# A change to a kernel

A Trainium2 kernel in raw Bass. Each change is traced through the code before it is run; then its result is given, and at the end why.

## The inputs

From the reference program:

~~~python
D_MODEL = 1024
BATCH = 1
SEQ = 256
DEPTH = 2
N_EVEN = (DEPTH + 1) // 2
N_ODD = DEPTH // 2
DN_ALPHA = (2.0 * DEPTH) ** 0.25
DN_BETA = (8.0 * DEPTH) ** -0.25
LN_EPS = 1e-5
NEG = -1e30
Q_BLOCK = 128
GM_WIDTH = D_MODEL // 2
GM_GROUPS = 4
GM_GROUP_DIM = GM_WIDTH // GM_GROUPS
GM_CHUNK = 128
MLA_HEADS = 8
MLA_NOPE = 64
MLA_ROPE = 32
MLA_V = 64
MLA_Q_RANK = D_MODEL // 4
MLA_KV_RANK = D_MODEL // 8
ROPE_BASE = 10000.0
AB_IN = 2 * GM_WIDTH + MLA_Q_RANK + MLA_KV_RANK + MLA_ROPE
AB_MIX = GM_WIDTH + MLA_HEADS * MLA_V
AB_SPLITS = (GM_WIDTH, 2 * GM_WIDTH, 2 * GM_WIDTH + MLA_Q_RANK,
             2 * GM_WIDTH + MLA_Q_RANK + MLA_KV_RANK)
NSA_HEADS = 16
NSA_GROUPS = 2
NSA_HPG = NSA_HEADS // NSA_GROUPS
NSA_DH = 64
NSA_CMP_LEN = 32
NSA_CMP_STRIDE = 16
NSA_CMP_HIDDEN = 256
NSA_SEL_LEN = 64
NSA_TOPK = 8
NSA_SEL_QBLOCK = 64
NSA_WINDOW = 512
NSA_BRANCHES = 3
NSA_KV = NSA_GROUPS * NSA_DH
C_MIX = NSA_HEADS * NSA_DH
NSA_FORCE = 1e4
MOE_GROUPS = 4
def setup_inputs(seed=0):
    out = dict(first_inputs(seed))
    for name, value in second_inputs(seed + 1).items():
        if name != "x":
            out[name + "_2"] = value
    return out
def setup_inputs(seed=0):
    import zlib
    import numpy as np
    out = dict(_drawn_inputs(seed))
    spreads = {}
    factors = {'ab_gm_ln_b': 7.038,
     'ab_mla_q_norm': 5.566,
     'ab_mla_kv_norm': 3.625,
     'c_cmp_pos': 3.972,
     'c_gate_b': 5.108,
     'moe_b_rg': 5.027,
     'moe_b_re': 5.488,
     'norm_mix_2': 7.652,
     'norm_ffn_2': 3.483,
     'attn_q_norm_2': 8.0,
     'attn_k_norm_2': 8.0,
     'moe_b_rg_2': 7.678,
     'moe_b_re_2': 6.547,
     'final_norm_2': 2.834}
    for name, (base, spread) in spreads.items():
        noise = np.random.default_rng([zlib.crc32(name.encode()), seed]).standard_normal(out[name].shape)
        drawn = base * np.exp(spread * noise) if base else spread * noise
        out[name] = __import__('jax').numpy.asarray(drawn.astype(out[name].dtype))
    for name, factor in factors.items():
        out[name] = (out[name] * factor).astype(out[name].dtype)
    return out
~~~

## The kernel

This version passes the check below. Parts that the changes do not touch are left out, as marked.

~~~python
from contextlib import ExitStack
import numpy as np
import concourse.bass as bass
from concourse import mybir
F32 = mybir.dt.float32
I32 = mybir.dt.int32
ALU = mybir.AluOpType
ACT = mybir.ActivationFunctionType
AX = mybir.AxisListType
P = 128
D = 1024
TOK = 256
TT = TOK // P
# ... lines 14 to 20 left out
NE = NG * EPG
CAP = 32
SIDE = P // CAP
ROUNDS = NE // SIDE
MAXPASS = TOK // CAP
START = 1
# ... lines 27 to 30 left out
FN1, FN2 = D // 4, D // 2
ALPHA = (2.0 * 2) ** 0.25
# ... lines 33 to 35 left out
    def __init__(self, kind, layer, fn=0):
        self.kind, self.layer, self.fn = kind, layer, fn
        self.slot0 = 0
        self.moe = 0
# ... lines 40 to 56 left out
def rows_before(moe, g):
    return sum(len(ns) for m in MOD_ROWS for h, ns in MOD_ROWS[m].items() if (m, h) < (moe, g))
class Place:
    def __init__(self, slot, use, after):
        self.slot, self.use, self.after = slot, use, after
def ring_places(plan):
    places = []
    last = {}
    uses = [0] * DEEP
    for ph in plan:
# ... lines 67 to 83 left out
def build_model(nc, a, out, plan):
    at = ring_places(plan)
    with ExitStack() as ctx:
        def sb(name, shape, dt=F32):
            return ctx.enter_context(nc.sbuf_tensor(name, shape, dt))
        def sem(name):
            return ctx.enter_context(nc.semaphore(name))
        ring = sb("ring", [P, RING, SLOT])
        X = sb("X", [P, TT, D])
        XT = sb("XT", [P, KC, TOK])
        HM = sb("HM", [P, TT, D])
        gain = sb("gain", [P, D])
        shift = sb("shift", [P, D])
        mod = sb("mod", [P, 6 * D])
        mod_rows = sb("mod_rows", [P, 512])
        select = sb("select", [P, 16])
        early_rows = sb("early", [P, D])
        raw = sb("raw", [P, 2 * KC])
        rope = sb("rope", [P, TT * 64])
        hgain = sb("hgain", [P, 2, 64])
        work = sb("work", [P, 11248])
        wr = sb("wr", [P, KC, 4 + NE])
# ... lines 106 to 112 stand in the diff
        iota_i = sb("iota_i", [P, CAP], I32)
        thresh = sb("thresh", [P, MAXPASS - 1])
        stat = sb("stat", [P, 64])
        half = sb("half", [P, 64])
        extra_f = sb("extra_f", [P, 4])
        extra_i = sb("extra_i", [1, 4, 2], I32)
        acc = ctx.enter_context(nc.psum_tensor("acc", [P, TT, D], F32))
        pa = ctx.enter_context(nc.psum_tensor("pa", [P, 2, 512], F32))
        pb = ctx.enter_context(nc.psum_tensor("pb", [P, 2, 512], F32))
        x_loaded = sem("x_loaded")
        select_loaded = sem("select_loaded")
        consts = sem("consts")
        full = [sem(f"slot{i}_full") for i in range(DEEP)]
        freed = sem("slot_freed")
        h_ready = sem("h_ready")
# ... lines 128 to 131 left out
        squared = sem("squared")
        x_ready = sem("x_ready")
        tile_squares = sem("tile_squares")
# ... lines 135 to 137 left out
        var_ready = sem("var_ready")
# ... lines 139 to 141 left out
        result_ready = sem("result_ready")
        out_done = sem("out_done")
        phase_done = sem("phase_done")
        S = {}
# ... lines 146 to 149 left out
        class Link:
            def __init__(self, eng, s):
                self.eng, self.s, self.n = eng, s, 0
            def __call__(self, ins):
                self.n += 1
                ins.then_inc(self.s, 1)
                self.eng.wait_ge(self.s, self.n)
# ... lines 157 to 159 left out
        def slot_wait(eng, q):
            eng.wait_ge(full[at[q].slot], FILL * at[q].use)
# ... lines 162 to 184 left out
        def source(ph):
            return X if ph.kind in ("ab", "nsa") or (ph.kind == "moe" and ph.fn == FN1) else HM
# ... lines 187 to 190 left out
        def input_wait(eng, ph, t=TT - 1):
            if ph.h == 0:
                eng.wait_ge(x_loaded, 16)
                eng.wait_ge(consts, CONSTS)
            else:
                eng.wait_ge(h_ready, TT * (ph.h - 1) + t + 1)
        def transpose_tensor(pe, src, ph=None):
# ... lines 198 to 204 left out
        def transpose_scalar(act, n, dst):
            act.wait_ge(xt_ps, 2 * n + 1)
            nc.scalar.copy(dst[:, :, 0:P], by_chunk(pa)).then_inc(xt_ready, 1)
# ... lines 208 to 210 left out
        def gain_pool(pool, n, g, b=None):
            if n:
                pool.wait_ge(ln_used, n)
            if b is None:
                pool.dma_start(gain[:, :], g.partition_broadcast(P)).then_inc(ln_loaded, 32)
                return
            pool.dma_start(gain[:, :], g.partition_broadcast(P)).then_inc(ln_loaded, 16)
            pool.dma_start(shift[:, :], b.partition_broadcast(P)).then_inc(ln_loaded, 16)
# ... lines 219 to 225 left out
        def pow_pool(pool, cols, eps=None, own=None):
            n = served.next()
            if own is None:
                pool.wait_ge(var_ready, varied.next())
            else:
                pool.wait_ge(tile_squares, own)
            x = stat[:, cols]
            if eps is not None:
                nc.gpsimd.tensor_scalar(x, x, eps, None, ALU.add).then_inc(eps_added, 1)
                pool.wait_ge(eps_added, n)
            else:
                pool.sem_inc(eps_added, 1)
            nc.gpsimd.tensor_tensor(x, x, half[:, 0:cols.stop - cols.start], ALU.pow).then_inc(rstd_ready, 1)
        def tile_pows(pool, eps):
            for t in range(TT):
# ... lines 241 to 261 stand in the diff
            dve.sem_inc(ln_used, 1)
        junk = work[:, 0:D]
        def mod_of(i):
            return mod[:, i * D:(i + 1) * D]
        def square_scalar(act, x, col, to=junk, ready=var_ready):
            nc.scalar.activation(to, x, ACT.Square, scale=float(D) ** -0.5, accum_out=stat[:, col:col + 1]).then_inc(squared, 1)
            act.wait_ge(squared, squares.next())
            act.sem_inc(ready, 1)
        def squares_scalar(act, first, to=junk):
# ... lines 271 to 276 stand in the diff
            dve.sem_inc(ln_used, 1)
        def scaled_vector(dve, ln, link, n):
            dve.wait_ge(row_copied, n)
# ... lines 280 to 288 stand in the diff
                to = by_partition(to, FN2)
                halves = [(x[:, h], s[:, h], m[:, h], to[:, h]) for h in range(FN2 // FN1)]
# ... lines 291 to 296 stand in the diff
            last.then_inc(h_ready, 1)
            dve.wait_ge(h_ready, h)
        def gated_vector(dve, link, which, t, n):
            link(nc.vector.tensor_tensor(HM[:, t, :], acc[:, t, :], mod_of(which)[:, :], ALU.mult))
            nc.vector.tensor_tensor(X[:, t, :], X[:, t, :], HM[:, t, :], ALU.add).then_inc(x_ready, 1)
            dve.wait_ge(x_ready, n)
        def mixed_vector(dve, ph, link):
            nxt = plan[ph.i + 1]
            dve.wait_ge(row_copied, ROWS_BY[ph.kind])
# ... lines 306 to 318 left out
        m_yg = XT[:, :, P:TOK]
# ... lines 320 to 326 left out
        lent = [area.take(SLOT), area.take(SLOT), mod[:, 0:SLOT]]
        R = [{n: sem(f"{n}{k}") for n in (
            "p_ready", "pw_ready", "rank_next", "gathered", "xg_copied", "pwt_ps", "pwt_copied", "silu_done", "hh_ready", "ht_ps", "ht_copied", "y_copied", "added")} for k in ("", "_x")]
        xfull = [sem(f"xslot{i}_full") for i in range(XSLOTS)]
# ... lines 331 to 336 stand in the diff
        def moe_names(ph):
            if ph.fn == FN1:
                return a["moe_w_gate"][ph.layer], a["moe_w_up"][ph.layer], a["moe_w_down"][ph.layer]
            return a["moe_w1_2"][ph.layer], a["moe_w3_2"][ph.layer], a["moe_w2_2"][ph.layer]
        def router_pool(pool, ph):
            s = "" if ph.fn == FN1 else "_2"
            if ph.moe:
                pool.wait_ge(assign_ready, ph.moe)
            for lo, hi, n in ((0, NG, "g"), (NG, NG + NE, "e")):
                w = a[f"moe_w_r{n}{s}"][ph.layer]
                for h in range(2):
                    form = "(k p) n -> p k n" if ph.fn == FN1 else "(p k) n -> p k n"
                    pool.dma_start(wr[:, 4 * h:4 * h + 4, lo:hi], w[h * 512:(h + 1) * 512].rearrange(form, p=P)).then_inc(wr_loaded, 16)
                pool.dma_start(br[:, lo:hi], a[f"moe_b_r{n}{s}"][ph.layer].partition_broadcast(P)).then_inc(wr_loaded, 16)
        def next_router_pool(pool, ph):
            if ph.i + 1 < len(plan) and plan[ph.i + 1].kind == "moe":
                router_pool(pool, plan[ph.i + 1])
        def router_tensor(pe, ph):
            src = source(ph)
            for t in range(TT):
                if t:
                    warm_tensor(pe, pb[:, 0, :], 8)
                input_wait(pe, ph, t)
                for k in range(KC):
# ... lines 361 to 373 stand in the diff
            nc.tensor.matmul(pb[:, 0, NE:2 * NE], before[:, :], m_a[:, 1, :], start=True, stop=False)
            nc.tensor.matmul(pb[:, 0, NE:2 * NE], ones[:, :], m_a[:, 0, :], start=False, stop=True)
            nc.tensor.matmul(pb[:, 1, 0:NE], ones[:, :], m_a[:, 0, :], start=True, stop=False)
            nc.tensor.matmul(pb[:, 1, 0:NE], ones[:, :], m_a[:, 1, :], start=False, stop=True).then_inc(ranks_done, 1)
# ... lines 378 to 387 stand in the diff
            nc.scalar.copy(by_partition(HM[:, t, :], FN1), X[:, t, :].rearrange("p (h f r) -> p h f r", h=1, f=P)).then_inc(by_run, 1)
        def router_scalar(act, ph):
# ... lines 390 to 394 left out
        def router_vector(dve, ph, link):
# ... lines 396 to 409 left out
            v.tensor_tensor(m_g[1], lg, bc(gmax.unsqueeze(2), [P, TT, NG]), ALU.subtract).then_inc(rexp_in, 1)
# ... lines 411 to 419 left out
            v.tensor_tensor(dif, l2, l1, ALU.subtract).then_inc(rexp_in, 1)
# ... lines 421 to 437 left out
        def overfull_vector(dve, ph, link):
# ... lines 439 to 444 left out
            dve.sem_inc(extra_ready, 1)
# ... lines 446 to 464 left out
        def round_sync(sp, ph, g, wait_free, fills, slot_of, inc):
            gate, up, down = moe_names(ph)
# ... lines 467 to 525 left out
        def round_tensor(pe, ph, r, t, wait_full, free, slot_of, whole=False, g=None):
# ... lines 527 to 532 left out
            pe.wait_ge(r["p_ready"], t + 1 + START)
            pe.wait_ge(r["y_copied"], 2 * t + START)
# ... lines 535 to 540 left out
            pe.wait_ge(r["pw_ready"], t + 1 + START)
            pe.wait_ge(r["hh_ready"], t + START)
# ... lines 543 to 545 left out
            pe.wait_ge(r["pwt_copied"], t + 1 + START)
            pe.wait_ge(r["ht_copied"], t + START)
            pe.wait_ge(r["xg_copied"], 2 * (t + 1) + START)
# ... lines 549 to 561 left out
            pe.wait_ge(r["hh_ready"], t + 1 + START)
# ... lines 563 to 566 left out
            pe.wait_ge(r["ht_copied"], t + 1 + START)
# ... lines 568 to 571 left out
            for c in range(0 if whole else n_down):
                wait_full(n_up + c)
                held = slot_of(n_up + c).rearrange("p (j f) -> p j f", j=SIDE)
                for h in range(2):
                    for j in range(SIDE):
                        last = nc.tensor.matmul(pa[j * CAP:(j + 1) * CAP, h, :], m_ht[:, c, j * CAP:(j + 1) * CAP],
                                                held[:, j, h * 512:(h + 1) * 512], start=(c == 0), stop=(c == n_down - 1))
                last.then_inc(*free)
            pe.wait_ge(r["y_copied"], 2 * (t + 1) + START)
            for tt in range(TT):
# ... lines 582 to 587 stand in the diff
            act.wait_ge(r["gathered"], t + 1 + START)
            nc.scalar.copy(m_xg[:, 0:4, :], pa[:, 0, :].rearrange("p (k c) -> p k c", c=P)).then_inc(r["xg_copied"], 1)
            if r is R[0]:
                rows_scalar(act, ph, g)
            freed_gate(act)
# ... lines 593 to 600 stand in the diff
            ex = bass.ds(g * SIDE, SIDE)
            shape = [P, TT, SIDE, CAP]
            dve.wait_ge(r["rank_next"], t + START)
            dve.wait_ge(r["gathered"], t + START)
# ... lines 605 to 608 left out
            dve.wait_ge(r["p_ready"], t + 1 + START)
            if r is R[0] and g == 0:
                weights_vector(dve, ph, link)
                overfull_vector(dve, ph, link)
            dve.wait_ge(r["pwt_ps"], t + START)
            v.tensor_tensor(gated, one, bc(m_w[:, :, ex].unsqueeze(3), shape), ALU.mult).then_inc(r["pw_ready"], 1)
            v.tensor_scalar(m_rank[:, :, ex], m_rank[:, :, ex], float(CAP), None, ALU.subtract).then_inc(r["rank_next"], 1)
            dve.wait_ge(r["gathered"], t + 1 + START)
            v.tensor_copy(m_xg[:, 4:8, :], pa[:, 1, :].rearrange("p (k c) -> p k c", c=P)).then_inc(r["xg_copied"], 1)
            dve.wait_ge(r["pwt_ps"], t + 1 + START)
            v.tensor_copy(m_pwt, pb[:, 1, 0:TOK]).then_inc(r["pwt_copied"], 1)
            if r is R[0]:
                rows_vector(dve, ph, link, g)
            dve.wait_ge(r["silu_done"], t + 1 + START)
            freed_up(dve)
# ... lines 624 to 631 stand in the diff
                whole_sync(sp, ph, g)
            sp.wait_ge(extra_ready, ph.moe + 1)
            more = sp.value_load(extra_i[0:1, ph.moe, 0:1], min_val=0, max_val=MAXPASS - 1)
            base = sp.value_load(extra_i[0:1, ph.moe, 1:2], min_val=0, max_val=4 * (MAXPASS - 1))
            unit = UNITS // n
            with sp.If(more > 0):
                sp.wait_ge(freed, ph.slot0 + ROUNDS * n)
                with sp.Fori(0, more) as ps:
                    with sp.Fori(0, ROUNDS) as g:
                        t = (base + ps) * ROUNDS + g
# ... lines 642 to 645 left out
            sp.wait_ge(xfreed, (base + more) * (ROUNDS * UNITS) + CREDIT)
        def moe_tensor(pe, ph):
            n = moe_slots(ph.fn)
            router_tensor(pe, ph)
            for g in range(ROUNDS):
                q = ph.slot0 + g * n
                round_tensor(pe, ph, R[0], g + ROUNDS * ph.moe, lambda i: slot_wait(pe, q + i), (freed, 1),
# ... lines 653 to 655 left out
            base = pe.value_load(extra_i[0:1, ph.moe, 1:2], min_val=0, max_val=4 * (MAXPASS - 1))
            unit = UNITS // n
            with pe.If(more > 0):
                pe.wait_ge(R[0]["y_copied"], 2 * ROUNDS * (ph.moe + 1) + START)
                with pe.Fori(0, more) as ps:
                    with pe.Fori(0, ROUNDS) as g:
                        t = (base + ps) * ROUNDS + g
                        def wait_full(i):
                            pe.wait_ge(xfull[i % XSLOTS], t * (FILL * UNITS // XSLOTS) + 32 * unit * (i // XSLOTS + 1))
                        round_tensor(pe, ph, R[1], t, wait_full, (xfreed, unit), lambda i: ring[:, i % XSLOTS, :])
        def moe_other(eng, ph, body, last=False):
            n = moe_slots(ph.fn)
            up = n - ph.fn // P
            for g in range(ROUNDS):
                body(R[0], g + ROUNDS * ph.moe, g,
# ... lines 671 to 678 stand in the diff
            unit = UNITS // n
            with eng.If(more > 0):
                eng.wait_ge(R[0]["added"], ROUNDS * (ph.moe + 1) + START)
                eng.wait_ge(R[0]["rank_next"], ROUNDS * (ph.moe + 1) + START)
                with eng.Fori(0, more) as ps:
                    with eng.Fori(0, ROUNDS) as g:
                        t = (base + ps) * ROUNDS + g
                        body(R[1], t, g,
                             lambda e: e.wait_ge(xfreed, t * UNITS + (CREDIT + unit * up)),
                             lambda e: e.wait_ge(xfreed, t * UNITS + (CREDIT + unit * up)),
                             lambda e: e.wait_ge(xfreed, t * UNITS + (CREDIT + UNITS)))
            if last:
                eng.wait_ge(R[1]["added"], (base + more) * ROUNDS + START)
# ... lines 692 to 698 stand in the diff
            g.affine_select(out=ident[:, :], in_=ident[:, :], compare_op=ALU.not_equal, fill=1.0, base=0,
                            pattern=[[-1, P]], channel_multiplier=1).then_inc(consts, 1)
            link(g.memset(before[:, :], 1.0))
            g.affine_select(out=before[:, :], in_=before[:, :], compare_op=ALU.is_gt, fill=0.0, base=0,
                            pattern=[[1, P]], channel_multiplier=-1).then_inc(consts, 1)
            link(g.memset(causal[:, :], 0.0))
            g.affine_select(out=causal[:, :], in_=causal[:, :], compare_op=ALU.is_ge, fill=NEG, base=0,
                            pattern=[[-1, P]], channel_multiplier=1).then_inc(consts, 1)
            link(g.iota(iota_i[:, :], pattern=[[1, CAP]], base=1, channel_multiplier=0))
            g.tensor_copy(iota[:, :], iota_i[:, :]).then_inc(consts, 1)
            link(g.tensor_copy(thresh[:, :], iota_i[:, 0:MAXPASS - 1]))
            link(g.tensor_scalar(thresh[:, :], thresh[:, :], float(CAP), None, ALU.mult))
            g.memset(extra_f[:, :], 0.0).then_inc(consts, 1)
# ... lines 712 to 719 left out
        part_copied, row_ps, row_copied = sem("part_copied"), sem("row_ps"), sem("row_copied")
# ... lines 721 to 763 left out
        def block_scalar(act, ph, layer, n, early):
# ... lines 765 to 767 left out
            nc.scalar.copy(d_part(n, early), d_bank).then_inc(part_copied, 1)
# ... lines 769 to 778 left out
        flat_xt = XT[:, 0:4, :].rearrange("p k c -> p (k c)")
        def rows_tensor(pe, ph, g):
# ... lines 781 to 786 left out
            for i, n in enumerate(blocks):
                nc.tensor.matmul(pa[:, i, :], bc(select[:, n:n + 1], [P, P]), mod_rows[:, :], start=True, stop=True).then_inc(row_ps, 1)
        def rows_done(pe, ph, g):
            if g in MOD_ROWS.get(ph.moe, {}):
                pe.wait_ge(row_copied, rows_before(ph.moe, g) + 2)
        def rows_scalar(act, ph, g):
# ... lines 793 to 799 left out
            for i, n in enumerate(blocks):
                act.wait_ge(row_ps, rows_before(ph.moe, g) + i + 1)
                dst = mod[:, n * 512:(n + 1) * 512] if n < MODC else c_mod[:, (n - MODC) * 512:(n - MODC + 1) * 512]
                nc.scalar.copy(dst, pa[:, i, :]).then_inc(row_copied, 1)
# ... lines 804 to 807 left out
            if (ph.moe, g) == (1, 3):
                act.wait_ge(cx_rstd, 2)
                for t in range(TT):
                    nc.scalar.mul(g_cx[:, t, :], g_cx[:, t, :], stat[:, 34 + t:35 + t]).then_inc(cx_normed, 1)
        def rows_vector(dve, ph, link, g):
            v = nc.vector
            if (ph.moe, g) == (1, 2):
                dve.wait_ge(small, ph.small)
                dve.wait_ge(row_copied, 4)
                link(v.scalar_tensor_tensor(c_mod[:, D:], c_mod[:, D:], 1.0, early_rows[:, :], ALU.add, ALU.mult))
            if (ph.moe, g) == (1, 4):
                dve.wait_ge(row_copied, 8)
                link(v.scalar_tensor_tensor(mod_of(1), mod_of(1), 1.0, early_rows[:, :], ALU.add, ALU.mult))
            if ph.moe == 1 and g in (4, 5):
# ... lines 822 to 825 left out
                if t == TT - 1:
                    dve.sem_inc(cx_ready, 1)
# ... lines 828 to 837 left out
        def context_done(pe, ph, g):
            if ph.moe == 1 and g >= ROUNDS - TT:
                pe.wait_ge(cx_copied, g - (ROUNDS - TT) + 1)
        def context_scalar(act, ph, g):
            if ph.moe == 1 and g >= ROUNDS - TT:
                t = g - (ROUNDS - TT)
                act.wait_ge(cx_ps, t + 1)
                nc.scalar.copy(g_hct[:, :, t * P:(t + 1) * P], by_chunk(pa)).then_inc(cx_copied, 1)
# ... lines 846 to 897 left out
        def att_scalar(act, ph, sp):
            n0, n = ph.att0, ph.natt
            for i in range(n + 3):
# ... lines 901 to 919 left out
                if j >= 0 and j % sp["per_pair"] == sp["per_pair"] - 1:
                    act.wait_ge(s_pv, n0 + j + 1)
                    to, heads = sp["out"](j // sp["per_pair"])
# ... lines 923 to 925 left out
        def att_vector(dve, ph, sp):
            n0, n = ph.att0, ph.natt
            v = nc.vector
            for i in range(n + 1):
# ... lines 930 to 944 left out
                if j >= 0:
# ... lines 946 to 949 left out
                    if sp["gate"]:
                        sums = sums.rearrange("p (t u) -> p t u", u=2)
                        v.tensor_tensor(sums, sums, sp["gate"](j), ALU.mult).then_inc(s_gated, 1)
# ... lines 953 to 959 left out
        def out_tensor(pe, ph, q0):
# ... lines 961 to 975 left out
            pe.sem_inc(mix_done, 1)
# ... lines 977 to 1016 left out
        TURN_AT = {5: 0, 6: 1}
# ... lines 1018 to 1031 left out
        def gqa_tensor(pe, ph):
            def w_of(k):
                return slot(ph.slot0 + k // 2)[:, 0:3072].rearrange("p (k c) -> p k c", k=2)[:, k % 2, :]
            pe.wait_ge(R[0]["y_copied"], 2 * ROUNDS * 2 + START)
# ... lines 1036 to 1074 left out
            def extra(pe, i):
# ... lines 1076 to 1079 left out
                if i in TURN_AT:
# ... lines 1081 to 1086 left out
                    for c in range(4):
                        last = nc.tensor.transpose(second_heads(h)[0][:, c, :], HM[:, 1, (4 * h + c) * P:(4 * h + c + 1) * P], ident[:, :])
                    last.then_inc(qt_ps, 1)
            att_tensor(pe, ph, gqa_spec(extra))
            out_tensor(pe, ph, ph.slot_mod + MODC)
        def gqa_scalar(act, ph):
            moe = plan[ph.i - 2]
            for t in range(TT):
                act.wait_ge(h_ready, TT * moe.lnh + t + 1)
                square_scalar(act, X[:, t, :], 32 + t, flat_xt, tile_squares)
            act.wait_ge(kv_done, 1)
            for t in range(TT):
                nc.scalar.copy(g_k[:, 2 + t, :, 0, :], pa[:, t, 0:256].rearrange("p (j e) -> p j e", j=NKV)).then_inc(cx_kv, 1)
                nc.scalar.copy(g_v[:, 2 + t, :], pa[:, t, 256:512]).then_inc(cx_kv, 1)
            transpose_scalar(act, ph.xt, XT)
# ... lines 1102 to 1104 left out
            nc.scalar.copy(HM[:, 0, :], acc[:, 1, :]).then_inc(q_copied, 1)
            act.wait_ge(kt_ps, 1)
            nc.scalar.copy(g_kt[:, 0:2, :], pa[:, :, :]).then_inc(kt_copied, 1)
            nc.scalar.copy(g_kt[:, 2:4, :], pb[:, :, :]).then_inc(kt_copied, 1)
            act.wait_ge(freed, ph.slot0 + 4)
            nc.scalar.activation(g_sq[1], acc[:, 0, :], ACT.Square).then_inc(q_squared, 1)
            nc.scalar.copy(HM[:, 1, :], acc[:, 0, :]).then_inc(q_copied, 1)
            act.wait_ge(qt_ps, 1)
            nc.scalar.mul(g_q[:, 0:4, 0:P], acc[:, 1, 0:512].rearrange("p (k c) -> p k c", c=P), HD ** -0.5).then_inc(qt_copied, 1)
            def extra(act, i):
                if i in BLOCK_AT:
                    block_scalar(act, ph, 1, BLOCK_AT[i], None)
                if i in TURN_AT:
                    turned, to = second_heads(TURN_AT[i])
                    act.wait_ge(qt_ps, 2 + TURN_AT[i])
                    nc.scalar.mul(to, turned, HD ** -0.5).then_inc(qt_copied, 1)
            att_scalar(act, ph, gqa_spec(extra))
        def gqa_vector(dve, ph, link):
# ... lines 1123 to 1142 left out
            v.tensor_scalar(stat[:, 32:48], stat[:, 32:48], 1.0 / HD, RMS_EPS, ALU.mult, ALU.add).then_inc(var_ready, 1)
# ... lines 1144 to 1165 left out
            def spread(t):
# ... lines 1167 to 1169 left out
                v.tensor_scalar(cols, cols, 1.0 / HD, RMS_EPS, ALU.mult, ALU.add).then_inc(var_ready, 1)
# ... lines 1171 to 1179 left out
            dve.sem_inc(q_ready, 1)
# ... lines 1181 to 1183 left out
            def extra(dve, i):
# ... lines 1185 to 1188 left out
                elif i <= 3:
                    rotate(heads(1), 1, 0, (i - 1,))
                    if i == 3:
                        dve.sem_inc(q_ready, 1)
# ... lines 1193 to 1222 left out
        def fourier_tensor(pe, ph):
            input_wait(pe, ph)
            pe.wait_ge(f_loaded, 16)
            for c in range(KC):
                if c >= 4:
                    pe.wait_ge(f_copied[c % 2], c // 2 - 1)
                for t in range(TT):
                    last = nc.tensor.matmul((pa, pb)[c // 2 % 2][:, c % 2, :], HM[:, t, c * P:(c + 1) * P], f_tab[:, t, :, :],
# ... lines 1231 to 1238 left out
                        last = nc.tensor.matmul(acc[:, c // 4, (c % 4) * TOK:(c % 4 + 1) * TOK], f_tab[:, i, s, (c % 2) * P:(c % 2 + 1) * P],
                                                f_a[:, 2 * g + i, s * TOK:(s + 1) * TOK], start=(i + s == 0), stop=(i + s == 2))
# ... lines 1241 to 1247 stand in the diff
                nc.scalar.copy(f_a[:, c, 0:TOK], ps[:, 0:TOK])
                nc.scalar.mul(f_a[:, c, TOK:], ps[:, TOK:], -1.0).then_inc(f_copied[1], 1)
            act.wait_ge(f_done, 1)
            nc.scalar.copy(XT[:, 0:4, :], acc[:, 0, :].rearrange("p (k c) -> p k c", c=TOK)).then_inc(s_out, 1)
# ... lines 1252 to 1258 stand in the diff
                v.tensor_copy(f_a[:, c, 0:TOK], ps[:, 0:TOK])
                v.tensor_scalar(f_a[:, c, TOK:], ps[:, TOK:], -1.0, None, ALU.mult).then_inc(f_copied[0], 1)
# ... lines 1261 to 1331 left out
        def ab_pool(pool, ph):
            pool.wait_ge(consts, CONSTS)
# ... lines 1334 to 1402 left out
        def ab_scalar(act, ph):
# ... lines 1404 to 1411 left out
            act.dma_start(gain[:, 0:GW], a["ab_gm_ln_g"][0].partition_broadcast(P)).then_inc(b_small, 16)
            act.dma_start(gain[:, GW:D], a["ab_gm_ln_b"][0].partition_broadcast(P)).then_inc(b_small, 16)
# ... lines 1414 to 1420 left out
            nc.scalar.activation(b_u, pa[:, :, :].rearrange("p a (m c) -> p (a m) c", m=2), ACT.Gelu_apprx_tanh).then_inc(gelu_ready, 1)
            act.wait_ge(latt_ps, 1)
            nc.scalar.copy(b_latt, pb[:, :, :].rearrange("p a (m c) -> p (a m) c", m=2)[:, 0:3, :]).then_inc(latt_copied, 1)
# ... lines 1424 to 1433 left out
        def ab_vector(dve, ph, link):
# ... lines 1435 to 1478 left out
            mv = stat[:, 24:28].rearrange("p (t s) -> p t s", s=2)
# ... lines 1480 to 1522 left out
        SH, SG, SD = 16, 2, 64
        CL, CS = 32, 16
        NB = TOK // CS - CL // CS + 1
# ... lines 1526 to 1560 left out
        def nsa_spec(extra=None, extra_vector=None):
# ... lines 1562 to 1590 left out
            return dict(CAUSAL, scores=scores, values=values, more_blocks=more_blocks, width=lambda i: (6 + i % 2 * 2) * P, masked=True,
                        per_pair=2, extra=extra, extra_vector=extra_vector, out=lambda n: (XT[:, n, :], acc[:, 0, 0:TOK]),
                        pt=work[:, 9200:11248].rearrange("p (a c) -> p a c", a=2),
                        gate=lambda i: n_gate[:, :, (i % 2 + 1) * SH + i // 2 * 2:(i % 2 + 1) * SH + i // 2 * 2 + 2])
# ... lines 1595 to 1600 left out
        def nsa_pool(pool, ph):
# ... lines 1602 to 1614 left out
            for m, fill in ((n_open, 0.0), (n_shut, NEG)):
                nc.gpsimd.affine_select(out=m, in_=m, compare_op=ALU.is_ge, fill=fill, base=-(CL - 1),
                                        pattern=[[P, TT], [-CS, NB]], channel_multiplier=1).then_inc(n_opened, 1)
# ... lines 1618 to 1699 left out
        def nsa_scalar(act, ph):
# ... lines 1701 to 1708 left out
            def scaled(b):
# ... lines 1710 to 1734 left out
        def nsa_vector(dve, ph, link):
# ... lines 1736 to 1771 left out
            def block_max(g):
                e = n_e[:, :, heads(g), 0:NB]
                link(v.tensor_reduce(n_max[:, :, heads(g)], e, AX.X, ALU.max))
                v.tensor_tensor(e, e, bc(n_max[:, :, heads(g)].unsqueeze(3), [P, TT, GH, NB]), ALU.subtract).then_inc(n_xin, 1)
# ... lines 1776 to 1781 left out
            def block_weights(g):
# ... lines 1783 to 1785 left out
                dve.sem_inc(n_pr, 1)
# ... lines 1787 to 1802 left out
        last_ph = plan[-1]
        final = last_ph.kind not in ("ab", "nsa") and last_ph.fn != FN1
        @block.sync
        def _(sp):
            sp.dma_start(X[:, :, :], a["x"].rearrange("(t p) d -> p t d", p=P)).then_inc(x_loaded, 16)
# ... lines 1808 to 1811 left out
            for t in range(TT):
                if final:
                    sp.wait_ge(result_ready, t + 1)
                else:
                    sp.wait_ge(phase_done, len(plan))
                sp.dma_start(out[t * P:(t + 1) * P, :], X[:, t, :]).then_inc(out_done, 16)
# ... lines 1818 to 1840 left out
        def _(pe):
            pe.sem_inc(xfreed, CREDIT)
            for r in R:
                for s in r.values():
                    pe.sem_inc(s, START)
            for ph in plan:
                if ph.kind == "moe":
                    moe_tensor(pe, ph)
                elif ph.kind != "mod":
                    dict(ab=ab_tensor, nsa=nsa_tensor, gqa=gqa_tensor, fourier=fourier_tensor)[ph.kind](pe, ph)
        @block.scalar
        def _(act):
            for ph in plan:
                if ph.kind == "moe":
                    if ph.fn == FN2:
                        squares_scalar(act, ph.x0 - TT)
                    if ph.fn == FN1:
                        by_run_scalar(act, ph, 0)
                    transpose_scalar(act, ph.xt, XT)
# ... lines 1860 to 1870 stand in the diff
            dve.wait_ge(x_loaded, 16)
            dve.wait_ge(consts, CONSTS)
            dve.wait_ge(select_loaded, 16)
            for ph in plan:
                if ph.kind == "moe":
                    transpose_vector(dve, ph.xt, XT)
                    router_vector(dve, ph, link)
# ... lines 1878 to 1887 stand in the diff
                if ph.i + 1 < len(plan) and ph.fn == FN1 and plan[ph.i + 1].kind == "mod":
                    dve.sem_inc(x_ready, TT)
# ... lines 1890 to 1897 stand in the diff
    moe = xt = h = ln = small = att = out_ = masked = mix = x = 0
    for i, (kind, layer, fn) in enumerate(kinds):
        ph = Phase(kind, layer, fn)
        ph.i = i
        block1 = kind in ("ab", "nsa") or fn == FN1
        if not block1 and kind != "mod":
            h += 1
        ph.narrow = sum(q.fn == FN1 for q in plan)
        ph.slot0, ph.moe, ph.xt, ph.h, ph.ln, ph.att0, ph.out0, ph.masked0 = slot, moe, xt, h, ln, att, out_, masked
        ph.natt = {"ab": 4, "nsa": 16, "gqa": 16}.get(kind, 0)
        ph.slot_mod = slot + {"nsa": 6, "gqa": 4}.get(kind, 0)
        ph.nout = {"ab": 5, "nsa": 8, "gqa": 8, "fourier": 2}.get(kind, 0)
        small += 16 * {"ab": 0, "nsa": 9, "moe": 0, "gqa": 0, "fourier": 0, "mod": 0}[kind]
        ph.small = small
        slot += ph.slots()
        moe += kind == "moe"
        xt += {"mod": 0, "fourier": 0, "gqa": 1}.get(kind, 1)
# ... lines 1915 to 1917 left out
        ln += kind not in ("mod", "gqa")
        ph.lnh = h
        h += block1
        ph.mix = mix
        mix += kind in ("ab", "nsa", "gqa", "fourier")
# ... lines 1923 to 1929 stand in the diff
    n = 16
    inv = np.float32(10000.0) ** (-np.arange(n, dtype=np.float32) / np.float32(n))
# ... lines 1932 to 1973 left out
~~~

## The check

Each version is built for the chip and then run in the instruction-level simulator with its race detector on. The run must end, and the outputs must be finite and agree with the reference within bounds. A version can fail by a data race, a semaphore race, a deadlock, NaN or inf, wrong values, a read of memory that it has not written, or a refusal by the build. The simulator fills memory that was never written with NaN and refuses most reads of bytes that still belong to an earlier tile.

## Change 1, to the kernel above

~~~diff
--- before.py
+++ after.py
@@ -106,7 +106,7 @@
         br = sb("br", [P, 4 + NE])
         ident = sb("ident", [P, P])
         ones = sb("ones", [P, P])
-        zeros = sb("zeros", [P, P])
+        scaled = sb("scaled", [P, P])
         before = sb("before", [P, P])
         causal = sb("causal", [P, P])
         iota = sb("iota", [P, CAP])
@@ -241,21 +241,29 @@
                 pow_pool(pool, slice(32 + t, 33 + t), eps)
         def rstd_wait(dve):
             dve.wait_ge(rstd_ready, awaited.next())
+        def tile_wait(eng, ph, t):
+            if t == 0:
+                eng.wait_ge(first_added, ph.moe + 1)
+            else:
+                eng.wait_ge(R[0]["added"], ROUNDS * (ph.moe + 1) + START)
         def ln_vector(dve, ph, link, mixed=False):
             dve.wait_ge(ln_loaded, 32 * (ph.ln + 1))
             v = nc.vector
             for t in range(TT):
+                x = X[:, t, :]
+                total = x if mixed else acc[:, t, :]
+                st, mv = stat[:, 12 * t:12 * t + 12], stat[:, 24 + 2 * t:26 + 2 * t]
                 if mixed:
                     dve.wait_ge(mix_done, TT * ph.mix + t + 1)
-                x = X[:, t, :]
-                st, mv = stat[:, 12 * t:12 * t + 12], stat[:, 24 + 2 * t:26 + 2 * t]
-                link(v.scalar_tensor_tensor(x, x, ALPHA, acc[:, t, :], ALU.mult, ALU.add))
+                    link(v.scalar_tensor_tensor(x, x, ALPHA, acc[:, t, :], ALU.mult, ALU.add))
+                else:
+                    tile_wait(dve, ph, t)
                 for h in range(2):
-                    last = v.bn_stats(st[:, 6 * h:6 * h + 6], X[:, t, h * 512:(h + 1) * 512])
+                    last = v.bn_stats(st[:, 6 * h:6 * h + 6], total[:, h * 512:(h + 1) * 512])
                 link(last)
                 link(v.bn_aggr(mv, st))
                 v.tensor_scalar(stat[:, 32 + t:33 + t], mv[:, 1:2], LN_EPS, None, ALU.add).then_inc(var_ready, 1)
-                link(v.scalar_tensor_tensor(x, x, mv[:, 0:1], gain[:, :], ALU.subtract, ALU.mult))
+                link(v.scalar_tensor_tensor(x, total, mv[:, 0:1], gain[:, :], ALU.subtract, ALU.mult))
                 rstd_wait(dve)
                 v.scalar_tensor_tensor(x, x, stat[:, 32 + t:33 + t], shift[:, :], ALU.mult, ALU.add).then_inc(h_ready, 1)
                 dve.wait_ge(h_ready, TT * ph.lnh + t + 1)
@@ -271,6 +279,13 @@
             for t in range(TT):
                 act.wait_ge(x_ready, first + t + 1)
                 square_scalar(act, X[:, t, :], 32 + t, to)
+        def summed_squares_scalar(act, ph):
+            for t in range(TT):
+                tile_wait(act, ph, t)
+                square_scalar(act, acc[:, t, :], 32 + t, flat_xt, sum_squared)
+                act.sem_inc(var_ready, 1)
+        def sum_squared_wait(dve, ph, t):
+            dve.wait_ge(sum_squared, TT * (ph.moe - 2) + t + 1)
         def scale_vector(dve, ln, link, which):
             dve.wait_ge(ln_loaded, 32 * (ln + 1))
             link(nc.vector.scalar_tensor_tensor(shift[:, :], mod_of(which + 1), 1.0, gain[:, :], ALU.add, ALU.mult))
@@ -280,9 +295,11 @@
             dve.wait_ge(ln_loaded, 32 * (ln + 1))
             link(nc.vector.scalar_tensor_tensor(mod_of(1), mod_of(1), 1.0, gain[:, :], ALU.add, ALU.mult))
             dve.sem_inc(ln_used, 1)
-        def modulate_vector(dve, link, which, t, h):
+        def modulate_vector(dve, link, which, t, h, summed=None):
             v = nc.vector
-            x, s, m, to = X[:, t, :], shift[:, :] if which == 3 else mod_of(1), mod_of(which), HM[:, t, :]
+            if summed:
+                sum_squared_wait(dve, summed, t)
+            x, s, m, to = acc[:, t, :] if summed else X[:, t, :], shift[:, :] if which == 3 else mod_of(1), mod_of(which), HM[:, t, :]
             halves = [(x, s, m, to)]
             if which == 3:
                 x, s, m = (z.rearrange("p (h f r) -> p h f r", h=FN2 // FN1, f=P) for z in (x, s, m))
@@ -291,6 +308,8 @@
             for x, s, m, to in halves:
                 last = v.tensor_tensor(to, x, s, ALU.mult)
             link(last)
+            if summed:
+                v.tensor_copy(X[:, t, :], acc[:, t, :])
             rstd_wait(dve)
             for x, s, m, to in halves:
                 last = v.scalar_tensor_tensor(to, to, stat[:, 32 + t:33 + t], m, ALU.mult, ALU.add)
@@ -331,6 +350,7 @@
         xfreed = sem("xslot_freed")
         by_run = sem("source_by_run")
         logits_done, ranks_done = sem("logits_done"), sem("ranks_done")
+        first_added, sum_squared = sem("first_tile_added"), sem("sum_squared")
         assign_ready, extra_ready = sem("assign_ready"), sem("extra_ready")
         rexp_in, rexp_out = sem("router_exp_in"), sem("router_exp_out")
         wr_loaded = sem("router_loaded")
@@ -361,13 +381,13 @@
                     last = nc.tensor.transpose(by_chunk((pa, pb)[t])[:, k, :], src[:, t, k * P:(k + 1) * P], ident[:, :])
                 last.then_inc(xt_ps, 1)
                 if t == 0:
-                    clear_tensor(pe, ph, 0)
+                    carry_tensor(pe, ph, 0)
                     pe.wait_ge(wr_loaded, 96 * (ph.moe + 1))
                 pe.wait_ge(xt_ready, 2 * ph.xt + t + 1)
                 for k in range(KC):
                     last = nc.tensor.matmul(pa[:, 0, t * 64:t * 64 + NG + NE], XT[:, k, t * P:(t + 1) * P], wr[:, k, :], start=(k == 0), stop=(k == KC - 1))
             last.then_inc(logits_done, 1)
-            clear_tensor(pe, ph, 1)
+            carry_tensor(pe, ph, 1)
             warm_tensor(pe, pb[:, 0, :], 6)
             pe.wait_ge(assign_ready, ph.moe + 1)
             nc.tensor.matmul(pb[:, 0, 0:NE], before[:, :], m_a[:, 0, :], start=True, stop=True)
@@ -378,10 +398,10 @@
             warm_tensor(pe, pa[:, 0, :], 4)
         def warm_tensor(pe, bank, n):
             for i in range(n):
-                nc.tensor.matmul(bank[:, 0:P], zeros[:, :], ident[:, :], start=True, stop=True)
-        def clear_tensor(pe, ph, t):
+                nc.tensor.matmul(bank[:, 0:P], scaled[:, :], ident[:, :], start=True, stop=True)
+        def carry_tensor(pe, ph, t):
             for h in range(2):
-                nc.tensor.matmul(acc[:, t, h * 512:(h + 1) * 512], zeros[:, :], source(ph)[:, t, h * 512:(h + 1) * 512],
+                nc.tensor.matmul(acc[:, t, h * 512:(h + 1) * 512], (scaled if ph.fn == FN1 else ident)[:, :], X[:, t, h * 512:(h + 1) * 512],
                                  start=True, stop=True)
         def by_run_scalar(act, ph, t):
             input_wait(act, ph, t)
@@ -582,6 +602,8 @@
                 for h in range(2):
                     last = nc.tensor.matmul(acc[:, tt, h * 512:(h + 1) * 512], m_pwt[:, tt * P:(tt + 1) * P],
                                             m_yg[:, 4 * h:4 * h + 4, :], start=False, stop=True, skip_group_check=True)
+                if g == ROUNDS - 1 and tt == 0:
+                    last.then_inc(first_added, 1)
             last.then_inc(r["added"], 1)
         def round_scalar(act, ph, r, t, g, freed_gate, freed_all):
             fn = ph.fn
@@ -593,8 +615,9 @@
             nc.scalar.activation(m_silu[:, 0:fn], pb[:, 0, 0:fn], ACT.Silu).then_inc(r["silu_done"], 1)
             if r is R[0]:
                 context_scalar(act, ph, g)
-            freed_all(act)
-            nc.scalar.copy(m_yg[:, 0:4, :], pa[:, 0, :].rearrange("p (k c) -> p k c", c=P)).then_inc(r["y_copied"], 1)
+            if fn == FN1:
+                freed_all(act)
+                nc.scalar.copy(m_yg[:, 0:4, :], pa[:, 0, :].rearrange("p (k c) -> p k c", c=P)).then_inc(r["y_copied"], 1)
         def round_vector(dve, ph, link, r, t, g, freed_up, freed_all):
             fn = ph.fn
             v = nc.vector
@@ -624,8 +647,15 @@
             v.tensor_tensor(m_hh[:, 0:fn], m_silu[:, 0:fn], pb[:, 1, 0:fn], ALU.mult).then_inc(r["hh_ready"], 1)
             dve.wait_ge(r["ht_ps"], t + 1 + START)
             v.tensor_copy(m_ht[:, 0:fn // P, :], pb[:, 0, 0:fn].rearrange("p (c s) -> p c s", s=P)).then_inc(r["ht_copied"], 1)
+            if r is R[0] and g == 0 and ph.moe == 3:
+                dve.wait_ge(row_copied, rows_before(ph.moe, 1))
             freed_all(dve)
-            v.tensor_copy(m_yg[:, 4:8, :], pa[:, 1, :].rearrange("p (k c) -> p k c", c=P)).then_inc(r["y_copied"], 1)
+            if fn == FN1:
+                v.tensor_copy(m_yg[:, 4:8, :], pa[:, 1, :].rearrange("p (k c) -> p k c", c=P)).then_inc(r["y_copied"], 1)
+            else:
+                for h in range(2):
+                    v.tensor_tensor(m_yg[:, 4 * h:4 * h + 4, :], pa[:, h, :].rearrange("p (k c) -> p k c", c=P),
+                                    mod_of(5)[:, h * 512:(h + 1) * 512].rearrange("p (k c) -> p k c", c=P), ALU.mult).then_inc(r["y_copied"], 1)
         def moe_sync(sp, ph):
             n = moe_slots(ph.fn)
             for g in range(ROUNDS):
@@ -671,8 +701,6 @@
                      lambda e: e.wait_ge(freed, ph.slot0 + g * n + up - 2),
                      lambda e: e.wait_ge(freed, ph.slot0 + g * n + up),
                      lambda e: e.wait_ge(freed, ph.slot0 + g * n + n))
-            if last:
-                eng.wait_ge(R[0]["added"], ROUNDS * (ph.moe + 1) + START)
             eng.wait_ge(extra_ready, ph.moe + 1)
             more = eng.value_load(extra_i[0:1, ph.moe, 0:1], min_val=0, max_val=MAXPASS - 1)
             base = eng.value_load(extra_i[0:1, ph.moe, 1:2], min_val=0, max_val=4 * (MAXPASS - 1))
@@ -692,7 +720,9 @@
         def tables_pool(pool, link):
             g = nc.gpsimd
             g.memset(ones[:, :], 1.0).then_inc(consts, 1)
-            g.memset(zeros[:, :], 0.0).then_inc(consts, 1)
+            link(g.memset(scaled[:, :], 0.0))
+            g.affine_select(out=scaled[:, :], in_=scaled[:, :], compare_op=ALU.not_equal, fill=ALPHA, base=0,
+                            pattern=[[-1, P]], channel_multiplier=1).then_inc(consts, 1)
             g.memset(half[:, :], -0.5).then_inc(consts, 1)
             g.memset(mod_rows[:, :], 0.0).then_inc(consts, 1)
             link(g.memset(ident[:, :], 0.0))
@@ -1241,7 +1271,6 @@
             last.then_inc(f_done, 1)
             out_tensor(pe, ph, ph.slot0)
         def fourier_scalar(act, ph):
-            squares_scalar(act, ph.x0 - TT, flat_xt)
             for c in range(1, KC, 2):
                 act.wait_ge(f_ps, c + 1)
                 ps = (pa, pb)[c // 2 % 2][:, c % 2, :]
@@ -1252,7 +1281,7 @@
         def fourier_vector(dve, ph, link):
             v = nc.vector
             for t in range(TT):
-                modulate_vector(dve, link, 0, t, TT * (ph.h - 1) + t + 1)
+                modulate_vector(dve, link, 0, t, TT * (ph.h - 1) + t + 1, plan[ph.i - 2])
             for c in range(0, KC, 2):
                 dve.wait_ge(f_ps, c + 1)
                 ps = (pa, pb)[c // 2 % 2][:, c % 2, :]
@@ -1860,11 +1889,11 @@
                     if ph.fn == FN1:
                         by_run_scalar(act, ph, 1)
                     router_scalar(act, ph)
-                    moe_other(act, ph, lambda r, t, g, gate, up, every: round_scalar(act, ph, r, t, g, gate, every))
+                    moe_other(act, ph, lambda r, t, g, gate, up, every: round_scalar(act, ph, r, t, g, gate, every), last=ph.fn == FN2)
+                    if ph.fn == FN2:
+                        summed_squares_scalar(act, ph)
                 elif ph.kind != "mod":
                     dict(ab=ab_scalar, nsa=nsa_scalar, gqa=gqa_scalar, fourier=fourier_scalar)[ph.kind](act, ph)
-            if final:
-                squares_scalar(act, last_ph.x0)
         @block.vector
         def _(dve):
             link = Link(dve, vec)
@@ -1878,10 +1907,6 @@
                     moe_other(dve, ph, lambda r, t, g, gate, up, every: round_vector(dve, ph, link, r, t, g, up, every), last=True)
                     if ph.fn == FN1:
                         ln_vector(dve, ph, link)
-                    else:
-                        dve.wait_ge(row_copied, rows_before(ph.moe + (ph.moe == 3), 0))
-                        for t in range(TT):
-                            gated_vector(dve, link, 5, t, ph.x0 + t + 1)
                 elif ph.kind != "mod":
                     dict(ab=ab_vector, nsa=nsa_vector, gqa=gqa_vector, fourier=fourier_vector)[ph.kind](dve, ph, link)
                 dve.sem_inc(phase_done, 1)
@@ -1890,8 +1915,10 @@
             if final:
                 dve.wait_ge(ln_loaded, 32 * (last_ph.ln + 2))
                 for t in range(TT):
+                    sum_squared_wait(dve, last_ph, t)
+                    link(nc.vector.tensor_tensor(HM[:, t, :], acc[:, t, :], gain[:, :], ALU.mult))
                     rstd_wait(dve)
-                    nc.vector.scalar_tensor_tensor(X[:, t, :], X[:, t, :], stat[:, 32 + t:33 + t], gain[:, :], ALU.mult, ALU.mult).then_inc(result_ready, 1)
+                    nc.vector.tensor_scalar(X[:, t, :], HM[:, t, :], stat[:, 32 + t:33 + t], None, ALU.mult).then_inc(result_ready, 1)
 def make_plan(kinds):
     plan = []
     slot = 0
@@ -1923,7 +1950,7 @@
         if block1:
             x = TT
         ph.x0 = x
-        x += 0 if block1 or kind == "mod" else TT
+        x += TT if kind in ("gqa", "fourier") else 0
         plan.append(ph)
     return plan
 def axis_tables():
~~~

### Trace

1. The diff, hunk by hunk.
- `zeros` becomes `scaled`, same [P, P] SBUF size.
- `tile_wait` is new. `ln_vector` reads `acc` directly after a MoE phase.
- `summed_squares_scalar` and `sum_squared_wait` are new: ScalarE squares `acc[:, t, :]` into `flat_xt`, then increments `sum_squared` and `var_ready`.
- `modulate_vector` may read `acc` and copy it into `X`.
- Semaphores `first_added` and `sum_squared` are new.
- `clear_tensor` becomes `carry_tensor`: `scaled` or `ident` times `X` into `acc`, `start=True`.
- `round_tensor` increments `first_added` after tile 0 of the last round.
- For FN2, both `m_yg` halves move to VectorE and are multiplied by `mod_of(5)`.
- `moe_other` drops its final wait on `R[0]["added"]`; ScalarE gets `last=ph.fn == FN2`.
- `scaled` is built by `affine_select`.
- Fourier, the final norm, and the `x_ready` counts in `make_plan` are adapted.

2. Constants. `link(g.memset(scaled[:, :], 0.0))` completes before the diagonal is filled with ALPHA, and the fill increments `consts` once. The old memset of `zeros` also did so once, so CONSTS is unchanged. `warm_tensor` now writes finite diagonal values in place of zeros, in banks that it cleared before with the same `start=True`. This closes.

3. Carry. A diagonal `lhsT` gives ALPHA·X for FN1 and X for FN2. `start=True` clears and sets the bits of each bank, and later matmuls use `start=False`, so they add. Is `X[:, t, :]` complete? For FN2, `modulate_vector` increments `h_ready` after VectorE's update of X was awaited through `x_ready`, and `router_tensor` executes `input_wait(pe, ph, t)` before the carry of that tile. Tile 0 is carried after wait 0, tile 1 after wait 1. This closes.

4. The gate. By columns, (sum of weights times y) times mod5 equals the sum of weights times (y·mod5), so gating `m_yg` is equivalent. The `tensor_tensor` has one PSUM input and one SBUF input, which VectorE allows. Each round gives two `y_copied` increments, both from VectorE, so `2 * (t + 1) + START` still holds. For MoE 3 round 0, the added wait is `rows_before(3, 1)`, which covers the rows of round 0. The table MOD_ROWS is left out, so which rows those are cannot be confirmed. ScalarE's rows for that round come before its silu, so the wait makes no cycle.

5. Counts. `first_added` rises once per MoE, matching `ph.moe + 1`. In the extra passes `g` is None in `round_tensor`, so nothing is added there. `sum_squared` gives 1, 2 for MoE 2 and 3, 4 for MoE 3, as `TT * (ph.moe - 2) + t + 1` asks. `x_ready`: gqa starts at 2, its MoE has x0 = 4 and waits for 3 and 4; fourier has x0 = 4 and its MoE x0 = 6, waiting for 5 and 6. The removed gated updates no longer count, and `make_plan` agrees.

6. Readers of `acc`. ScalarE reads tile 0 (banks 0 and 1) while TensorE writes tile 1 (banks 2 and 3), so no bank is shared. VectorE waits for `sum_squared` before it reads the same tile. In fourier, the copy to X is in VectorE's order before the instruction that increments `h_ready`, and `fourier_tensor` starts with `input_wait` for both tiles, so `acc` is not overwritten early. The final HM write comes after `sum_squared`, when the gathers that used HM are long past in TensorE's order.

7. What does ScalarE write in that square? The call is `square_scalar(act, acc[:, t, :], 32 + t, flat_xt, sum_squared)`, and `to` is `flat_xt = XT[:, 0:4, :]`: chunks 0 to 3, all 256 columns. `m_yg = XT[:, :, P:TOK]` is chunks 0 to 7, columns 128 to 255. They share chunks 0 to 3, columns 128 to 255.

8. Who still reads `m_yg` then? In the last round TensorE runs tt = 0, h = 0 and 1, and increments `first_added`; then tt = 1 with `m_yg[:, 4 * h:4 * h + 4, :]` as the moving operand. For h = 0 these are exactly chunks 0 to 3. Only after that comes `last.then_inc(r["added"], 1)`.

9. What holds ScalarE at t = 0? `tile_wait(act, ph, 0)` waits for `first_added` alone. Is there an earlier wait? `moe_other` with `last=True` formerly waited for `R[0]["added"]`; that line is deleted. What remains is `extra_ready`, which comes from round 0, and `R[1]["added"] >= (base + more) * ROUNDS + START`.
With more = 0 that value was already reached by earlier phases and START, so it orders nothing in this phase. The old square into `flat_xt` followed `x_ready`, which VectorE raised only after the `R[0]["added"]` wait.

10. Could the extra passes hide it? With more > 0, the whole branch waits for `R[0]["added"]`, and the final R[1] wait follows TensorE's last matmul, so that phase is ordered. Whether more is zero depends on the routing: an expert must receive more than 32 tokens. The inputs scale the router biases up, so overflow is possible in either FN2 phase. The routing cannot be computed from what is printed; one FN2 phase without overflow is enough for the fault.

11. Timing when more = 0: TensorE issues the tt = 1 matmuls right behind the increment, and each streams 512 columns. ScalarE is idle at its wait and starts the square at once. The write to XT therefore overlaps the h = 0 read of tile 1. The two are on different engines and no semaphore joins them. Besides the race, token outputs of tile 1 could be spoiled.

12. A second place: for the FN1 MoE before gqa, `ln_vector` raises `h_ready` for tile 0 after `first_added` only, and `gqa_scalar` then squares X tile 0 into `flat_xt`. VectorE's norm lies between, so the time is long, but with more = 0 no semaphore orders TensorE's tt = 1 read of `m_yg` before that write either. The same overlap of addresses appears.

13. Other operands: `bn_stats` and `scalar_tensor_tensor` take one tensor from PSUM each, and the `mv` pointer scalar is in SBUF. ACTIVATE on [P, 1024] of PSUM is within the 4K free limit. These close.

14. Weighing. Numerics, counts and bank use hold. The fault is the scratch output `flat_xt` overlying `m_yg` while tile 1 is still being added: the wait on tile 0 protects `acc` and not XT. It is met in any phase without extra passes, and only overflow in every affected phase would conceal it. The forecast is a data race on XT between ScalarE's square and TensorE's last matmuls.

Verdict before the run: it fails with a data race (chance of passing: 32 in 100).

### Result

The version failed with a data race.

~~~text
RaceCondition: Single-core race (core 0)
WRITE(XT) without proper synchronization with prior op READ(XT) which is PE instruction #2649, but this WRITE is only synchronized with PE instructions through #2648.
Prior Instruction I-4919 :  PE Matmult out=[dt.float32@acc_set+1024:[[2048, 128], [1, 512]]] in=[dt.float32@XT_set+128:[[2048, 128], [256, 4], [1, 128]], dt.float32@work_set+640:[[11248, 128], [1, 128]]] start_tensor_calc=False stop_tensor_calc=True tile_size=(128, 128) tile_position=(0, 0) 
Current Instruction I-9309 : ACT Activation wait:S[h_ready]>=7 out=[dt.float32@XT_set:[[2048, 128], [1, 1024]], dt.float32@stat_set+32:[[64, 128], [1, 1]]] in=[dt.float32@X_set:[[2048, 128], [1, 1024]], 0, 0.03125, 0] func=ActivationFunctionType.Square  update:S[squared]++1
~~~

## Trying a fix

Step 12 found this fault. I-9309, waiting `h_ready` >= 7, is the first square of `gqa_scalar` into `flat_xt`; I-4919 is PE #2649, the h = 0 read of `m_yg` for tile 1 (XT+128). ScalarE is synchronized only through #2648. Steps 7 to 9 give the FN2 twin.

~~~diff
--- before.py
+++ after.py
@@ -283,5 +283,5 @@
             for t in range(TT):
                 tile_wait(act, ph, t)
-                square_scalar(act, acc[:, t, :], 32 + t, flat_xt, sum_squared)
+                square_scalar(act, acc[:, t, :], 32 + t, HM[:, t, :], sum_squared)
                 act.sem_inc(var_ready, 1)
         def sum_squared_wait(dve, ph, t):
@@ -1122,4 +1122,5 @@
         def gqa_scalar(act, ph):
             moe = plan[ph.i - 2]
+            tile_wait(act, moe, 1)
             for t in range(TT):
                 act.wait_ge(h_ready, TT * moe.lnh + t + 1)
~~~

The gqa square now follows TensorE's last `m_yg` read through `R[0]["added"]`. The FN2 squares leave XT: `HM[:, t, :]` was last gathered before `first_added`, and VectorE rewrites it only after `sum_squared`. No count or space changes, and TensorE's last adds await nothing new. The risk is a left-out user of HM, or another early start hidden by this race, such as the gate rows of MoE 3; passing is more likely than not. Chance of passing: 74 in 100.

The patched version passed the check.

The run confirms that the two edits together close the reported pair and show no second fault; the patched version was not run on a chip, and neither hunk was tested alone. It cures the fault: VectorE still normalises tile 0 early, but gqa's first square gives up its overlap with tile 1's additions.

"was last gathered before `first_added`" fails with extra passes, whose gathers come later; ScalarE's wait on `R[1]["added"]` orders those. The gather lines are left out, so its HM reading is likely only. With extra passes in the MoE before gqa, "TensorE's last `m_yg` read" also comes after `R[0]["added"]`; VectorE's wait on `R[1]["added"]`, made before it raises `h_ready`, orders that read.

## Why change 1 failed

The deciding rule is in the message: a write must be ordered after the earlier read of the same bytes. Before the change the `R[0]["added"]` wait in `moe_other`, run by VectorE before `ln_vector`, protected gqa's square as well.

The Trainium skill says engines run in parallel and are ordered only by semaphores, so the missing order is real on a chip. VectorE's normalisation lies between, so whether the write would overtake the read is not settled; the failing version was not run on one.

The trace in hindsight. Step 12 names the reported pair. Steps 7 to 9 put the same overlap first at the FN2 square; no run reported that place, and the patched version moves its scratch output to HM.

Step 14 is false in "It is met in any phase without extra passes": in the printed code of the failing version `flat_xt` takes squares only after the FN1 MoE before gqa and after the two FN2 MoEs.

Step 10 rested on uncomputed routing. The message settles that no extra-pass wait ordered the FN1 phase before gqa; it leaves both FN2 phases open.

To carry over. When a wait for a whole result is split so that its first tile can be consumed early, check every later access that relied on the old wait: writes, scratch outputs included, against what the work on the remaining tiles still reads or writes, and reads against what it still writes; in PSUM check by bank and quadrant, reads against another engine's reads included.
